# A change to a kernel

A Trainium2 kernel in raw Bass. Each change is traced through the code before it is run; then its result is given, and at the end why.

## The inputs

From the reference program:

~~~python
D_MODEL = 1024
BATCH = 1
SEQ = 256
DEPTH = 2
HEAD_DIM = 64
N_SB_HEADS = 12
SB_WIDTH = N_SB_HEADS * HEAD_DIM
N_MEM_HEADS = 4
MEM_WIDTH = N_MEM_HEADS * HEAD_DIM
MEM_TOKENS = 256
MIX_WIDTH = SB_WIDTH + MEM_WIDTH
POOL_WINDOWS = (2, 4, 8, 16)
N_POOL_GROUPS = len(POOL_WINDOWS)
POOL_WIDTH = SB_WIDTH
POOL_GROUP = POOL_WIDTH // N_POOL_GROUPS
D_FF = -(-8 * D_MODEL // (3 * 256)) * 256
SB_BLOCK = 128
N_A_LAYERS = DEPTH // 2
N_B_LAYERS = DEPTH - N_A_LAYERS
EPS = 1e-6
DEPTH_2 = 1
PLE_DIM = 256
RMS_EPS = 1e-6
A_HEAD_DIM = 64
A_HEADS = D_MODEL // 128
A_WIDTH = A_HEADS * A_HEAD_DIM
MOBA_BLOCK = 256
MOBA_TOPK = 3
Q_CHUNK = 16
REL_BUCKETS = 32
REL_MAX_EXACT = REL_BUCKETS // 2
REL_MAX_DIST = 128
B_HEAD_DIM = 64
B_HEADS = D_MODEL // 128
B_WIDTH = B_HEADS * B_HEAD_DIM
DECAY_RANK = 64
ICLR_RANK = 64
GN_EPS = 64e-5
A_COLS = 4 * A_WIDTH
RW_COLS = 4 * B_WIDTH + DECAY_RANK + ICLR_RANK
IN_COLS = A_COLS + RW_COLS + 2 * D_MODEL
_drawn_inputs = setup_inputs
def setup_inputs(seed=0):
    out = dict(first_inputs(seed))
    for name, value in second_inputs(seed + 1).items():
        if name != "x":
            out[name + "_2"] = value
    return out
def setup_inputs(seed=0):
    import zlib
    import numpy as np
    out = dict(_drawn_inputs(seed))
    spreads = {}
    factors = {'mem_norm': 8.0,
     'b_norm_mix': 6.059,
     'k_k_2': 13.474,
     'ln_x_b_2': 4.283,
     'kv_norm': 3.185,
     'b_norm_ffn': 4.811}
    for name, (base, spread) in spreads.items():
        noise = np.random.default_rng([zlib.crc32(name.encode()), seed]).standard_normal(out[name].shape)
        drawn = base * np.exp(spread * noise) if base else spread * noise
        out[name] = __import__('jax').numpy.asarray(drawn.astype(out[name].dtype))
    for name, factor in factors.items():
        out[name] = (out[name] * factor).astype(out[name].dtype)
    return out
~~~

## The kernel

This version passes the check below. Parts that the changes do not touch are left out, as marked.

~~~python
from contextlib import ExitStack
import numpy as np
import concourse.bass as bass
from concourse import mybir
from concourse.alu_op_type import AluOpType as ALU
ACT = mybir.ActivationFunctionType
F32 = mybir.dt.float32
F32R = mybir.dt.float32r
AX_X = mybir.AxisListType.X
P = 128
D = 1024
T = 256
# ... lines 13 to 22 left out
CHUNK = 64
# ... lines 24 to 78 left out
HEADS_AT = len(MASKS) * CHUNK
CARRY_AT = HEADS_AT + P
N_MASK = CARRY_AT + T
def masks():
    r, c = np.indices((P, CHUNK))
    r = r % CHUNK
# ... lines 85 to 90 left out
    out.append(np.indices((P, T))[1] % CHUNK != 0)
# ... lines 92 to 100 left out
def program(nc, io, out):
    ctx = ExitStack()
    with ctx:
        def sem(name):
            return ctx.enter_context(nc.semaphore(name))
# ... lines 106 to 182 left out
        AM1 = sb("AM1", [P, 2, 4, CHUNK], F32, gram_b)
        LK1 = sb("LK1", [P, 2, 4, CHUNK], F32, gram_b)
        MM1 = sb("MM1", [P, 2, 4, CHUNK], F32, gram_b)
        YM1 = sb("YM1", [P, 2, 4, CHUNK], F32, gram_b)
# ... lines 187 to 189 left out
        MAT1 = sb("MAT1", [P, 2, 4, CHUNK], F32, outer_b)
        SAO1 = sb("SAO1", [P, 2, 4, CHUNK], F32, outer_b)
# ... lines 192 to 218 left out
        AM = sb("AM", [P, 2, 4, CHUNK], F32, gram_a)
        LK = sb("LK", [P, 2, 4, CHUNK], F32, gram_a)
        MM = sb("MM", [P, 2, 4, CHUNK], F32, gram_a)
        YM = sb("YM", [P, 2, 4, CHUNK], F32, gram_a)
        gram_a.close()
        WU = sb("WU", [P, 2, 4, P], F32, mats)
        MAT = sb("MAT", [P, 2, 4, CHUNK], F32, mats)
        SAO = sb("SAO", [P, 2, 4, CHUNK], F32, mats)
        NN = sb("NN", [P, 2, 4, CHUNK], F32, mats)
        MB = sb("MB", [P, 2, 4, CHUNK], F32, mats)
# ... lines 229 to 239 left out
        AMs, LKs, MMs, YMs = (AM, AM1), (LK, LK1), (MM, MM1), (YM, YM1)
# ... lines 241 to 250 left out
        SIG = sb("SIG", [P, 2, 2, T], F32, late)
        late.close()
        front = ctx.enter_context(nc.psum_tensor("ps01", [P, 2, 512], F32))
        ps = [front[:, 0, :], front[:, 1, :]]
        middle = ctx.enter_context(nc.psum_tensor("ps23", [P, 2, 512], F32))
        ps += [middle[:, 0, :], middle[:, 1, :]]
        ps += [ctx.enter_context(nc.psum_tensor(f"ps{i}", [P, 512], F32)) for i in range(4, 6)]
        both = ctx.enter_context(nc.psum_tensor("ps67", [P, 2, 512], F32))
        ps += [both[:, 0, :], both[:, 1, :]]
        PROJ, STAT, LOG, TRA, OUTP = ps[0:2], ps[2], ps[3:5], ps[5], ps[6:8]
        DOWN = OUTP
        GATE_UP = (both, front)
        loaded = [sem(f"loaded{i}") for i in range(SLOTS)]
        vecs_in, x_in, mem_in, group_in = sem("vecs_in"), sem("x_in"), sem("mem_in"), sem("group_in")
        hi_ready, lo_ready = sem("hi_ready"), sem("lo_ready")
        unit_done = sem("unit_done")
        evac_done = sem("evac_done")
        x_done = sem("x_done")
        lower_in = sem("lower_in")
        x_part = sem("x_part")
        xh_ready, xl_ready = sem("xh_ready"), sem("xl_ready")
        mh_ready, ml_ready = sem("mh_ready"), sem("ml_ready")
        hh_ready, hl_ready = sem("hh_ready"), sem("hl_ready")
        eh_ready, el_ready = sem("eh_ready"), sem("el_ready")
        gate_in, silu_done, h_done = sem("gate_in"), sem("silu_done"), sem("h_done")
        sq_done, stat_done, rv_done, rs_done = sem("sq_done"), sem("stat_done"), sem("rv_done"), sem("rs_done")
        const_done = sem("const_done")
        plain_done = sem("plain_done")
        pool_chain, dve_chain, act_chain = sem("pool_chain"), sem("dve_chain"), sem("act_chain")
        att_logits, att_max, att_exp, att_norm = sem("att_logits"), sem("att_max"), sem("att_exp"), sem("att_norm")
        att_turned, att_copied, att_pv, att_out = sem("att_turned"), sem("att_copied"), sem("att_pv"), sem("att_out")
        pads_done, inv_done, pooled_done = sem("pads_done"), sem("inv_done"), sem("pooled_done")
        first_in, second_in, one_in = sem("first_in"), sem("second_in"), sem("one_in")
        mem_next, mem_rest = sem("mem_next"), sem("mem_rest")
        piece_hi, piece_lo = sem("piece_hi"), sem("piece_lo")
        sums_done, squared, rc_done = sem("sums_done"), sem("squared"), sem("rc_done")
        squared_rest = sem("squared_rest")
        grouped_done, grouped_free = sem("grouped_done"), sem("grouped_free")
        sb_z, sb_abs, sb_exp, sb_ln, sb_sp = sem("sb_z"), sem("sb_abs"), sem("sb_exp"), sem("sb_ln"), sem("sb_sp")
        sb_cum, sb_wt, sb_pv, sb_out = sem("sb_cum"), sem("sb_wt"), sem("sb_pv"), sem("sb_out")
        sb_upper, sb_lower, sb_consts = sem("sb_upper"), sem("sb_lower"), sem("sb_consts")
        stored = sem("stored")
        filled, taken = [sem(f"filled{b}") for b in range(8)], [sem(f"taken{b}") for b in range(8)]
        table_stored, table_in = sem("table_stored"), sem("table_in")
        masks_in, low_in, buckets_in, table_done, table_out = (sem("masks_in"), sem("low_in"), sem("buckets_in"),
                                                               sem("table_done"), sem("table_out"))
        bias_in = [sem("bias_in0"), sem("bias_in1")]
        bias_half = bias_in
        h_ready, rsp_done, shifted, tanh_done, cum_done = (sem("h_ready"), sem("rsp_done"), sem("shifted"),
                                                           sem("tanh_done"), sem("cum_done"))
        kk_sq, kk_rv, kk_rn, bon_in, exp_done = sem("kk_sq"), sem("kk_rv"), sem("kk_rn"), sem("bon_in"), sem("exp_done")
        hats_done, own_max, own_exp, own_norm = sem("hats_done"), sem("own_max"), sem("own_exp"), sem("own_norm")
        own_y, yah_ready, yal_ready = sem("own_y"), sem("yah_ready"), sem("yal_ready")
# ... lines 304 to 309 stand in the diff
        y_sq, sum_taken, half_out = sem("y_sq"), sem("sum_taken"), sem("half_out")
        kk_done, rn_done, scan_done, s_ready = sem("kk_done"), sem("rn_done"), sem("scan_done"), sem("s_ready")
        root_in = sem("root_in")
        yb_done, ybh_ready, ybl_ready, merged = sem("yb_done"), sem("ybh_ready"), sem("ybl_ready"), sem("merged")
        y_done, p_in, ph_ready, pl_ready, sig_done, out_ready = (sem("y_done"), sem("p_in"), sem("ph_ready"),
                                                                 sem("pl_ready"), sem("sig_done"), sem("out_ready"))
        table = nc.dram_tensor("bias_table", (8, 2 * T), F32).ap()
        block = ctx.enter_context(nc.Block())
        def need(eng, semaphore, count):
            if not isinstance(count, int) or count > 0:
                eng.wait_ge(semaphore, count)
        def over_units(eng, u0, n, body):
            if n >= 8:
                with eng.Fori(0, n // 4) as i:
                    for j in range(4):
                        body(i * 4 + (u0 + j), (u0 + j) % 4)
                done = n - n % 4
            else:
                done = 0
            for j in range(done, n):
                body(u0 + j, (u0 + j) % 4)
        def width(u):
            return DN_TILES * P if U_DNA <= u < U_DNA + N_DN or U_DNB <= u < U_DNB + N_DN else UNIT
        HEADS = {"mem_a": 0, "mem_b": 4, "own": 8}
        plan = [("consts",), ("mem_in",), ("split", 1), ("mem_sum",), ("split", 2), ("unit_mk", 0), ("x_in",), ("unit_mv", 1),
                ("split", 3), ("x_square",), ("table",), ("x_sum",), ("pads",), ("unit_mk", U_MEMB), ("split", 4),
                ("unit_qm", U_IN), ("split", 5), ("hi", 6)]
        plan += [("unit_pool", U_IN + 1), ("logits", 0), ("logits", 1), ("lo", 6, 0), ("soft", 0), ("soft", 1), ("lo", 6, 1),
                 ("norm", 0), ("norm", 1), ("hi", 7), ("pool", 0)]
        plan += [("unit_pool", U_IN + 2), ("turn", 0), ("logits", 2), ("lo", 7, 0), ("soft", 2), ("lo", 7, 1), ("norm", 2),
                 ("hi", 8), ("pool", 1)]
        plan += [("unit_pool", U_IN + 3), ("pv", 0), ("turn", 1), ("logits", 3), ("lo", 8, 0), ("soft", 3), ("lo", 8, 1),
                 ("norm", 3), ("hi", 9), ("pool", 2)]
        plan += [("unit_mv", U_MVB), ("pv", 1), ("turn", 2), ("lo", 9, 0), ("grouped", 0), ("lo", 9, 1), ("grouped", 1), ("pv", 2),
                 ("turn", 3), ("grouped", 2), ("pv", 3)]
        plan += [("unit_out", U_OUTA + j) for j in range(4)]
        plan += [("xsplit", 0), ("gu", U_GUA), ("down", U_DNA)]
        plan += [("unit_k", K_UNITS[0]), ("stats", 3, 1), ("unit_k", K_UNITS[1]), ("esplit", 0), ("esplit", 1),
                 ("unit_k", K_UNITS[2]), ("unit_qm", M_UNITS[0]), ("log_table",)]
        plan += [("half", Q_UNITS[0], 0), ("blogits", 4), ("blogits", 5), ("half", Q_UNITS[0], 1), ("bnorm", 4), ("bnorm", 5),
                 ("half", V_UNITS[0], 0), ("sbz", 0), ("sblog", 0), ("bturn", 4), ("bturn", 5), ("half", V_UNITS[0], 1), ("sblog", 1)]
        dense = [("half", u, n) for u in (Q_UNITS[1], V_UNITS[1], Q_UNITS[2], V_UNITS[2]) for n in range(2)]
        dense += [("out_part", 0, 0, 0, 6), ("out_part", 0, 1, 0, 6), ("out_part", 1, 0, 0, 3)]
        between = {0: [("bpv", 4), ("bpv", 5)], 2: [("blogits", 6)], 3: [("bnorm", 6)], 4: [("bturn", 6)], 5: [("blogits", 7)],
                   6: [("bnorm", 7)], 7: [("bturn", 7)]}
        for h in range(NSB):
            ahead = h % 2 == 1 and h + 1 < NSB
            plan += [("sbz", h + 1)] if ahead else []
            plan += [("sbcum", h)]
            plan += [("sblog", h + 1)] if ahead else []
            plan += [("sbexp", h)] + between.get(h, []) + ([dense.pop(0)] if h < NSB - 1 else [])
            plan += [("sblog", h + 2)] if ahead else []
# ... lines 362 to 371 left out
        def twice(a):
            return a.unsqueeze(1).to_broadcast([P, 2, T])
# ... lines 374 to 382 left out
        def mask(name, n):
            k = MASKS.index(name) * CHUNK
            return cmask[:, k:k + CHUNK].unsqueeze(1).to_broadcast([P, n, CHUNK])
# ... lines 386 to 394 left out
        for lvl in range(5):
            slots += [both_groups("level_y", lvl), both_groups("level_n", lvl)]
# ... lines 397 to 446 left out
        A_, B_, SIDE = (OUT0, ST), (OUT1, LOG0), (LOG1, TR)
        PAIR = (both, middle)
        OWN_LOG = SIDE
        def gram_banks(g, wave):
            return (A_[g], B_[g]) if wave == 0 else SIDE
# ... lines 452 to 501 left out
        def _(pe):
# ... lines 503 to 573 left out
            def stats(n, cols):
# ... lines 575 to 581 left out
                need(pe, rv_done, n)
# ... lines 583 to 731 left out
            def logits(g):
# ... lines 733 to 737 left out
                need(pe, att_exp, g)
# ... lines 739 to 744 left out
            def turn(g):
                pe.wait_ge(att_norm, g + 1)
                need(pe, att_copied, g)
# ... lines 748 to 759 left out
            def pv(g):
                if g % 2:
                    pe.wait_ge(att_copied, g + 1)
                    need(pe, att_out, g // 2 - 1)
# ... lines 764 to 812 left out
            def out_bank(pair):
                n = PAIRS.index(pair)
                need(pe, sb_out, n - 1)
# ... lines 816 to 822 left out
            def sbz(h):
                pe.wait_ge(evac_done, first_group(max(Q_UNITS[h // 4], K_UNITS[h // 4])) + 1)
                need(pe, sb_wt, h - 1)
# ... lines 826 to 876 left out
            fills = turns()
            def claim(b):
                need(pe, taken[b], fills[b])
                fills[b] += 1
            def holds(b):
                need(pe, taken[b], fills[b])
            taken_at = {}
            def mark(name, *banks):
                taken_at[name] = [(b, fills[b]) for b in banks]
# ... lines 886 to 976 left out
            def to_channels(banks, n0=0):
                for n, b in enumerate(banks):
                    claim(b)
                    for j in range(4):
                        q = 4 * (n0 + n) + j
                        for hh in range(2):
                            w = NR[:, 2 * q + hh:2 * q + hh + 1].to_broadcast([P, HALF])
# ... lines 984 to 1005 left out
            def mturn(h):
# ... lines 1007 to 1014 left out
                turned[h] = fills[b]
# ... lines 1016 to 1028 left out
            def rows_of(par):
                return slice(CHUNK * par, CHUNK * par + CHUNK)
# ... lines 1031 to 1040 left out
            def grams(g, wave):
# ... lines 1042 to 1045 left out
                banks = gram_banks(g, wave)
                for b in banks:
                    claim(b)
                if wave == 0:
                    c_ = SIDE[g]
                    claim(c_)
                    for q in range(4):
                        for par in range(2):
                            r = slice((2 * (q % 2) + par) * CHUNK, (2 * (q % 2) + par + 1) * CHUNK)
                            last = mm(ps[c_][rows_of(1 - par), q * CHUNK:(q + 1) * CHUNK], KK[HALF:P, 2 * g + q // 2, r],
                                      AI[HALF:P, 2 * g + q // 2, r], q == 0)
                    last.then_inc(filled[c_], 1)
                for n, operands_ in enumerate(pairs):
                    for q in range(4):
                        for par in range(2):
                            for hh in range(2):
                                at = 2 * (q % 2) + par
                                w, x = (src[HALF * hh:HALF * hh + HALF, t + 2 * g + q // 2,
                                            off + at * CHUNK:off + (at + 1) * CHUNK] for src, t, off in operands_)
                                last = mm(ps[banks[hh]][rows_of(par), n * T + q * CHUNK:n * T + (q + 1) * CHUNK], w, x,
                                          n == 0 and q == 0)
                                if n == len(pairs) - 1 and q == 3 and par == 1:
                                    last.then_inc(filled[banks[hh]], 1)
                mark(("grams", g, wave), *banks)
            def four(g, col, f, crossed):
                claim(A_[g])
                for q in range(4):
                    c = slice(col + q * CHUNK, col + (q + 1) * CHUNK)
                    for hh in range(2):
                        for par in range(2):
                            r = rows_of(par if hh == 0 or not crossed else 1 - par)
                            o = rows_of(par if hh == 0 or crossed else 1 - par)
                            w, x = f(r, hh, q)
                            last = mm(ps[(A_, B_)[hh][g]][o, c], w, x, q == 0)
                last.then_inc(filled[A_[g]], 1)
            def level_y(g, lvl):
                am, nn = AMs[g], NNs[g]
                if lvl == 0:
                    pe.wait_ge(inverse_done, g + 1)
                    holds(B_[g])
                    four(g, 0, lambda r, hh, q: (am[r, hh, q, :], nn[r, hh, q, :]), False)
                    return
                claim(A_[g])
                for over in (False, True):
                    for q in range(4):
                        c = slice(over * T + q * CHUNK, over * T + (q + 1) * CHUNK)
                        for hh in range(2):
                            for par in range(2):
                                r, o = rows_of(par), rows_of(par if hh == 0 else 1 - par)
                                if over:
                                    last = mm(ps[(A_, B_)[hh][g]][o, c], nn[r, hh, q, :], ident[r, r])
                                else:
# ... lines 1098 to 1103 stand in the diff
                copied("tok", g, 2)
                b = SIDE[g]
                claim(b)
                for n in range(8):
                    hh, q = n // 4, n % 4
                    for par in range(2):
                        r = rows_of(par)
                        last = mm(ps[b][r, n * CHUNK:(n + 1) * CHUNK], LKs[g][r, hh, q, :],
                                  TOKs[g][2][r, q, hh * HALF:(hh + 1) * HALF], n == 0)
                last.then_inc(filled[b], 1)
                mark(("lv", g), b)
            def apply(g):
                holds(A_[g])
                copied("lv", g)
                copied("tok", g, 3)
                nn, rhs = NNs[g], RHSs[g]
                for hh, b in ((0, A_[g]), (1, B_[g])):
                    claim(b)
                    for q in range(4):
                        for par in range(2):
                            r = rows_of(par)
                            last = mm(ps[b][r, q * P:(q + 1) * P], nn[r, hh, q, :], rhs[r, hh, q, :], q == 0)
                    last.then_inc(filled[b], 1)
                if g == 0:
                    for b in SIDE:
                        claim(b)
                for q in range(4):
                    for hh in range(2):
                        for par, b in enumerate(SIDE):
                            r = rows_of(par)
                            c = slice(g * T + q * CHUNK, g * T + (q + 1) * CHUNK)
                            last = mm(ps[b][rows_of(hh), c], rhs[r, hh, q, 0:HALF], nn[r, hh, q, :], g == 0 and q == 0)
                            if g == 1 and hh == 1 and q == 3:
                                last.then_inc(filled[b], 1)
                mark(("apply", g), *SIDE)
            def chunks(g):
                copied("tok", g, 0)
                copied("tok", g, 1)
                a_, b_ = A_[g], B_[g]
                claim(a_)
                claim(b_)
                wu, (tb, tk, tv) = WUs[g], TOKs[g]
                def gain(b, col, r, hh, ctl, q):
                    o = rows_of(hh)
                    return mm(ps[b][o, col + ctl * HALF:col + (ctl + 1) * HALF], wu[r, hh, q, 0:HALF],
                              tb[r, q, hh * HALF:(hh + 1) * HALF])
                def new(b, col, r, hh, ctl, q, first):
                    o, ch = rows_of(hh), slice(hh * HALF, (hh + 1) * HALF)
                    dst = ps[b][o, col + ctl * HALF:col + (ctl + 1) * HALF]
                    mm(dst, tb[r, q, ch], wu[r, hh, q, HALF:P], first, False)
                    return mm(dst, tk[r, q, ch], tv[r, q, ch])
                for ctl in range(2):
# ... lines 1156 to 1164 left out
            def scan(g, c):
                b, col = ((B_[g], 0), (A_[g], P))[c - 2]
# ... lines 1167 to 1191 left out
            def state(g):
                banks = (B_[g], A_[g])
                for b in banks:
                    claim(b)
                y_taken[g], b_taken[g] = fills[A_[g]], fills[B_[g]]
                for ctl in range(2):
                    for i in range(2):
                        for par in range(2):
                            for hh in range(2):
                                c, o = 2 * i + par, rows_of(hh)
                                col = (2 * ctl + i) * CHUNK
                                last = mm(ps[banks[par]][o, col:col + CHUNK], ST8s[g][o, c, ctl, :],
                                          C[o, 2 * g + ctl, 1 + c * CHUNK:1 + (c + 1) * CHUNK], ctl == 0 and i == 0, False)
                last.then_inc(state_done, 1)
            def yt(g):
                banks = (B_[g], A_[g])
# ... lines 1208 to 1210 left out
                def local(w, x, done):
                    for q in range(4):
                        for hh in range(2):
                            for par in range(2):
                                r = rows_of(par)
                                last = mm(ps[banks[par]][rows_of(hh), q * CHUNK:(q + 1) * CHUNK], w(r, hh, q), x(r, hh, q),
# ... lines 1217 to 1222 left out
            def gn(g):
                pe.wait_ge(taken[B_[g]], b_taken[g])
                pe.wait_ge(taken[A_[g]], y_taken[g])
# ... lines 1226 to 1253 left out
            def root():
                pe.wait_ge(rs_done, 8)
                for i in range(2):
                    last = nc.tensor.transpose(STAT[:, i * P:(i + 1) * P], RSC[:, 1, i:i + 1].to_broadcast([P, P]), ident[:, :])
# ... lines 1258 to 1312 left out
        def _(act):
            def split_hi(u, s, n):
# ... lines 1315 to 1321 left out
                nc.scalar.activation(hi[:, s, 0:h], raw[:, s, 0:h], ACT.Copy).then_inc(hi_ready, 1)
                if isinstance(u, int) and u == 1:
                    act.wait_ge(loaded[s], 16)
                nc.scalar.activation(hi[:, s, h:n], raw[:, s, h:n], ACT.Copy).then_inc(hi_ready, 1)
# ... lines 1326 to 1346 left out
            def split_tile(dst, src, gain, ready):
                kw = {"scale": gain} if gain is not None else {}
                nc.scalar.activation(dst, src, ACT.Copy, **kw).then_inc(ready, 1)
            def rstd(n, cols):
                if n == 6:
                    skip(TR)
# ... lines 1353 to 1358 left out
            def mem_in_():
                nc.scalar.preload_act_table_set("sqrt_and_others")
                w = UNIT // 4
                def upper(n, into):
                    c = slice(n * w, (n + 1) * w)
                    nc.scalar.activation(hi[:, 0, c], raw[:, 0, c], ACT.Copy).then_inc(into, 1)
# ... lines 1365 to 1386 left out
            def unit_mv(u):
# ... lines 1388 to 1391 left out
                for i in range(2):
                    last = nc.scalar.activation(MV[:, 0 if u == 1 else 1, i, :], PROJ[g % 2][:, i * T:(i + 1) * T], ACT.Copy,
# ... lines 1394 to 1412 left out
            def gu(u0):
                layer = 0 if u0 == U_GUA else 1
                m0 = N_GU * layer
                def lower_terms(u, s):
                    act.wait_ge(unit_done, u + 1)
                    nc.scalar.activation(GU[:, s % 2, :, :], GATE_UP[(s - u0) % 2][:, :, T:2 * T],
                                         ACT.Copy).then_inc(lower_in, 1)
# ... lines 1420 to 1423 left out
                def hidden(u, s):
# ... lines 1425 to 1431 left out
                    nc.scalar.activation(dst, src, ACT.Copy).then_inc(hh_ready, 1)
# ... lines 1433 to 1439 left out
            def down(u0):
                layer = 0 if u0 == U_DNA else 1
                def half(u, s, n, m):
                    if n:
                        split_hi(u + AHEAD, (s + AHEAD) % 4, n)
                    if m is not None:
# ... lines 1446 to 1451 left out
                        nc.scalar.activation(dst, src, ACT.Copy, scale=gain).then_inc(xh_ready, 1)
# ... lines 1453 to 1469 left out
            def soft(g):
                act.wait_ge(att_max, g + 1)
                need(act, att_turned, g - 1)
# ... lines 1473 to 1476 left out
            def norm(g):
                act.wait_ge(rc_done, g + 1)
                act.wait_ge(att_exp, g + 1)
                for i in range(2):
                    last = nc.scalar.activation(PR[:, g % 2, i, :], PR[:, g % 2, i, :], ACT.Copy, scale=RC[:, g % 2, i:i + 1])
                last.then_inc(att_norm, 1)
            def turn(g):
                act.wait_ge(att_turned, g + 1)
                need(act, att_pv, g - 1)
                nc.scalar.activation(PTS[:, g % 2, :, :], TRA[:, :].rearrange("p (a b) -> p a b", a=2),
                                     ACT.Copy).then_inc(att_copied, 1)
            def pv(g):
                if g % 2:
                    act.wait_ge(att_pv, g + 1)
                    t = SBT + (g % 4) // 2
                    nc.scalar.activation(HH[:, t, :], OUTP[(g // 2) % 2][:, 0:T], ACT.Copy).then_inc(mh_ready, 1)
            def grouped(b):
                act.wait_ge(grouped_done, b + 1)
                bank = (LOG[0], LOG[1], OUTP[0])[b]
                for t in (2 * b, 2 * b + 1):
                    c = VEC["a_scale"] + t
                    nc.scalar.activation(HH[:, t, :], bank[:, (t % 2) * T:(t % 2 + 1) * T], ACT.Copy,
                                         scale=vec[:, c:c + 1]).then_inc(mh_ready, 1)
            def log_table():
                nc.scalar.preload_act_table_set("natural_log_exp_and_others")
                nc.scalar.activation(nones[:, :], ones[:, :], ACT.Copy, scale=-1.0)
                nc.scalar.activation(ntri[:, :], first_tri[:, :], ACT.Copy)
                nc.scalar.activation(unit[:, :], ident[:, :], ACT.Copy)
                nc.scalar.activation(notbefore[:, :], first_mask[:, :], ACT.Copy).then_inc(sb_consts, 1)
            def half(u, n):
# ... lines 1507 to 1510 left out
                nc.scalar.activation(hi[:, v % 4, n * h:(n + 1) * h], raw[:, v % 4, n * h:(n + 1) * h],
                                     ACT.Copy).then_inc(hi_ready, 1)
# ... lines 1513 to 1515 left out
            def bsoft(g):
                act.wait_ge(att_max, g + 1)
                need(act, att_turned, g - 1)
# ... lines 1519 to 1522 left out
            def bturn(g):
                act.wait_ge(att_turned, g + 1)
                need(act, att_pv, g - 1)
                nc.scalar.activation(PTS[:, g % 2, :, :], memory_bank(g)[:, :].rearrange("p (a b) -> p a b", a=2),
                                     ACT.Copy).then_inc(att_copied, 1)
            def bpv(g):
                if g % 2:
                    act.wait_ge(att_pv, g + 1)
                    n = PAIRS.index(f"m{(g - 4) // 2}")
                    nc.scalar.activation(HH[:, tile_of(n), :], OUTP[n % 2][:, 0:T], ACT.Copy).then_inc(mh_ready, 1)
            def sblog(h):
                act.wait_ge(sb_z, h + 1)
                L = LG[:, h % 2, :]
                need(act, sb_sp, h - 1)
# ... lines 1537 to 1541 left out
            def sbexp(h):
                act.wait_ge(sb_cum, h + 1)
                need(act, sb_pv, h - 1)
                nc.scalar.activation(WT[:, h % 2, :], z_bank(h)[:, 0:3 * P], ACT.Exp).then_inc(sb_wt, 1)
            def sbpv(pair):
                act.wait_ge(sb_pv, 2 * pair + 2)
                n = PAIRS.index(f"s{pair}")
                nc.scalar.activation(HH[:, tile_of(n), :], OUTP[n % 2][:, 0:T], ACT.Copy).then_inc(mh_ready, 1)
            fills = turns()
            def full(b):
                fills[b] += 1
                act.wait_ge(filled[b], fills[b])
            def skip(*banks):
                for b in banks:
                    fills[b] += 1
            def split_half(u, half):
                if u < N_UNITS:
# ... lines 1559 to 1561 left out
                    nc.scalar.activation(hi[:, u % 4, half * h:(half + 1) * h], raw[:, u % 4, half * h:(half + 1) * h],
                                         ACT.Copy).then_inc(hi_ready, 1)
# ... lines 1564 to 1586 left out
            def shift_in(part):
# ... lines 1588 to 1590 left out
                need(act, shifted, mixes[0])
                mixes[0] += 1
                for t in range(a, b):
                    c = VEC["mu_shift_2"] + t
                    last = nc.scalar.activation(shifted_to(part, t - a), C[:, t, 0:T], ACT.Copy, scale=vec[:, c:c + 1])
# ... lines 1596 to 1599 left out
            def keys_in():
                act.wait_ge(shifted, 1)
                for dst, f in ((KK, ACT.Copy), (TMP, ACT.Square)):
# ... lines 1603 to 1616 left out
            def low():
                for dst, bias, banks in ((SW, "w0_2", (LOG0, LOG1)), (AI, "a0_2", (OUT0, OUT1))):
                    for n, b in enumerate(banks):
                        full(b)
# ... lines 1621 to 1625 left out
                        low_banks[b] = fills[b]
            def z_silu():
                act.wait_ge(shifted, 5)
                nc.scalar.activation(C[:, 12:16, 1:], C[:, 12:16, 1:], ACT.Silu).then_inc(z_done, 1)
            def kk():
                skip(TR)
                act.wait_ge(kk_rv, 1)
                nc.scalar.activation(NR[:, :], NR[:, :], ACT.Sqrt).then_inc(rn_done, 1)
            def kk_norm():
                skip(LOG0, LOG1)
            def bonus():
                skip(LOG0, LOG1)
            def exps():
                act.wait_ge(cum_done, 1)
                nc.scalar.activation(QA[:, :, :], CUM[:, :, :], ACT.Exp, scale=-DECAY).then_inc(exp_done, 1)
                nc.scalar.activation(ED[:, :, :], CUM[:, :, CHUNK - 1::CHUNK], ACT.Exp, scale=-DECAY).then_inc(exp_done, 1)
                act.wait_ge(exp_done, 2)
                nc.scalar.activation(CUM[:, :, :], CUM[:, :, :], ACT.Exp, scale=DECAY).then_inc(exp_done, 1)
                nc.scalar.activation(SW[:, :, :], SW[:, :, :], ACT.Exp, scale=-DECAY).then_inc(exp_done, 1)
            def mlog(p):
                skip(*OWN_LOG)
            def madd(h):
                act.wait_ge(own_max, h + 1)
                e = h % 2
                for i in range(2):
                    last = nc.scalar.activation(PR[:, e, i, :], PR[:, e, i, :], ACT.Exp,
                                                bias=NM[:, e, i:i + 1], accum_out=SM[:, e, i:i + 1])
                last.then_inc(own_exp, 1)
            def mturn(h):
                b = turn_bank(h)
                if h >= 2:
                    act.wait_ge(filled[SIDE[0]], pv_count[h // 2 - 1])
                full(b)
                nc.scalar.activation(PTS[:, h % 2, :, :], ps[b][:, :].rearrange("p (a b) -> p a b", a=2),
                                     ACT.Copy).then_inc(taken[b], 1)
            pv_count = {}
            def mpv(p):
                fills[SIDE[0]] += 1
                pv_count[p] = fills[SIDE[0]]
            def own_out():
                act.wait_ge(own_y, 4)
                nc.scalar.activation(YAH[:, :, :], ZA[:, :, :], ACT.Copy).then_inc(yah_ready, 1)
            def tok(g, kind):
                b = SIDE[g]
                full(b)
                if kind < 3:
                    nc.scalar.activation(TOKs[g][kind], ps[b][:, :].rearrange("p (q c) -> p q c", q=4),
                                         ACT.Copy).then_inc(taken[b], 1)
                else:
                    src = ps[b][:, :].rearrange("p (q h c) -> p h q c", q=4, h=2)
                    nc.scalar.activation(RHSs[g][:, :, :, 0:HALF], src, ACT.Copy).then_inc(taken[b], 1)
            def grams(g, wave):
                skip(*gram_banks(g, wave), *((SIDE[g],) if wave == 0 else ()))
            def lv(g):
                b = SIDE[g]
                full(b)
# ... lines 1682 to 1688 stand in the diff
                b = A_[g]
                full(b)
                nc.scalar.activation(WUs[g][:, 0, :, :], ps[b][:, :].rearrange("p (q c) -> p q c", q=4),
                                     ACT.Copy).then_inc(taken[b], 1)
                skip(B_[g])
                if g == 0:
                    return
                for par, b in enumerate(SIDE):
                    full(b)
                    for n in range(2):
                        last = nc.scalar.activation(MATs[n].rearrange("p l (i r) t -> p l i r t", r=2)[:, :, :, par, :],
                                                    ps[b][:, n * T:(n + 1) * T].rearrange("p (l i t) -> p l i t", l=2, i=2),
                                                    ACT.Copy)
                    last.then_inc(taken[b], 1)
            def chunks(g):
                skip(A_[g], B_[g])
            def sa(g):
                if g == 0:
                    skip(*SIDE)
            def yt(g):
                for par, b in enumerate((B_[g], A_[g])):
                    full(b)
                    y = KK[:, 2 * g:2 * g + 2, :].rearrange("p l (i r t) -> p l i r t", i=2, r=2)[:, :, :, par, :]
                    nc.scalar.activation(y, ps[b][:, 0:T].rearrange("p (l i t) -> p l i t", l=2, i=2),
                                         ACT.Copy).then_inc(taken[b], 1)
            def gn(g):
                skip(SIDE[g])
            def gn2(g):
                skip(SIDE[g])
                act.wait_ge(gn_rv, g + 1)
                nc.scalar.activation(NR[:, 8 * g:8 * g + 8], NR[:, 8 * g:8 * g + 8], ACT.Sqrt).then_inc(gn_rs, 1)
            def gn3(g):
                skip(SIDE[g])
            def gn4(g):
                act.wait_ge(yb_done, g + 1)
                act.wait_ge(filled[SIDE[0]], pv_count[3])
                nc.scalar.activation(YBH[:, 2 * g:2 * g + 2, :], KK[:, 2 * g:2 * g + 2, :], ACT.Copy).then_inc(ybh_ready, 1)
            def unit_pb(u):
                for half in range(2):
                    j = 2 * (u - U_PB) + half
                    split_half(u + AHEAD, half)
                    act.wait_ge(merged, j + 1)
                    for m in (2 * j, 2 * j + 1):
                        split_tile(XH[:, m, :], SGT[:, m, :], None, xh_ready)
            def p_in_():
                act.wait_ge(p_in, 16)
                act.wait_ge(own_max, 8)
                for k in range(2):
                    split_tile(PH[:, k, :], PIN[:, k, :], None, ph_ready)
            def out2_first():
                ahead(U_OUT2)
                ahead(U_OUT2 + 1)
            def unit_out2(u):
# ... lines 1742 to 1756 left out
            def eup(j):
# ... lines 1758 to 1763 left out
                nc.scalar.activation(E[:, 2 * j:2 * j + 2, :], PROJ[(g + j) % 2][:, :].rearrange("p (a b) -> p a b", a=2),
                                     ACT.Copy).then_inc(evac_done, 1)
# ... lines 1766 to 1779 left out
            def unit_egate(u):
# ... lines 1781 to 1784 left out
                need(act, out_ready, 2 * (j - 1))
# ... lines 1786 to 1813 left out
        def _(dve):
# ... lines 1815 to 1835 left out
            def rstd(n, cols, eps=EPS):
                w = T + 2 if cols else T
                if n == 6:
                    full(TR)
                    dve.sem_inc(stat_done, 1)
                    need(dve, rs_done, n)
# ... lines 1842 to 1846 left out
                need(dve, rs_done, n)
# ... lines 1848 to 2072 left out
            def logits(g):
                dve.wait_ge(att_logits, g + 1)
                link(nc.vector.tensor_reduce(MX[:, g % 2, :], LOG[g % 2][:, :].rearrange("p (a b) -> p a b", a=2), AX_X, ALU.max))
                need(dve, att_exp, g - 1)
# ... lines 2077 to 2105 left out
            def blogits(g):
                dve.wait_ge(att_logits, g + 1)
                link(nc.vector.tensor_reduce(MX[:, g % 2, :], memory_bank(g)[:, :].rearrange("p (a b) -> p a b", a=2), AX_X, ALU.max))
                need(dve, att_exp, g - 1)
# ... lines 2110 to 2126 left out
            def sblog(h):
# ... lines 2128 to 2132 left out
                need(dve, sb_cum, h - 1)
# ... lines 2134 to 2145 left out
            fills = turns()
            def full(b):
                fills[b] += 1
                dve.wait_ge(filled[b], fills[b])
            def skip(*banks):
                for b in banks:
                    fills[b] += 1
# ... lines 2153 to 2244 left out
            def low():
                skip(LOG0, LOG1, OUT0, OUT1)
                low_banks.update({b: fills[b] for b in (LOG0, LOG1)})
# ... lines 2248 to 2256 left out
            def kk():
                full(TR)
                nc.vector.tensor_scalar(NR[:, :], ps[TR][:, 0:16], 1e-24, None, ALU.max).then_inc(taken[TR], 1)
                dve.wait_ge(taken[TR], fills[TR])
                nc.vector.reciprocal(NR[:, :], NR[:, :]).then_inc(kk_rv, 1)
            def kk_norm():
                for n, b in enumerate((LOG0, LOG1)):
                    full(b)
                    k = KK[:, 2 * n:2 * n + 2, :]
                    nc.vector.tensor_tensor(k, halves(ps[b][:, :]), k, ALU.mult).then_inc(taken[b], 1)
                dve.wait_ge(taken[LOG0], fills[LOG0])
                dve.wait_ge(taken[LOG1], fills[LOG1])
# ... lines 2269 to 2278 left out
            def bonus():
                skip(LOG0, LOG1)
                bonus_banks.update({b: fills[b] for b in (LOG0, LOG1)})
# ... lines 2282 to 2298 left out
            def mlog(p):
                skip(*OWN_LOG)
                for e, b in enumerate(OWN_LOG):
                    logit_fill[2 * p + e] = fills[b]
# ... lines 2303 to 2315 left out
                dve.wait_ge(own_exp, h + 1)
                link(nc.vector.reciprocal(RC[:, e, :], SM[:, e, :]))
                for i in range(2):
                    last = nc.vector.tensor_scalar(PR[:, e, i, :], PR[:, e, i, :], RC[:, e, i:i + 1], None, ALU.mult)
                last.then_inc(own_norm, 1)
            turned = {}
            def mturn(h):
                b = turn_bank(h)
                skip(b)
                turned[h] = fills[b]
            def mpv(p):
                b = SIDE[0]
                full(b)
                dve.wait_ge(za_done, p // 2 + 1)
                nc.vector.tensor_tensor(ZA[:, p, :], ps[b][:, 0:T], ZA[:, p, :], ALU.mult).then_inc(own_y, 1)
                dve.wait_ge(own_y, p + 1)
                dve.sem_inc(taken[b], 1)
            def own_out():
                dve.wait_ge(yah_ready, 1)
                lower(YAL[:, :, :], ZA[:, :, :], None, YAH[:, :, :]).then_inc(yal_ready, 1)
            def tok(g, kind):
                skip(SIDE[g])
            def quarters(a):
                return a.rearrange("p (q c) -> p q c", q=4)
            def eighths(a):
                return a.rearrange("p (n c) -> p n c", n=8)
            def flat(a):
                return a.rearrange("p h q c -> p (h q) c")
            def grams(g, wave):
                am, nn, mm = AMs[g], NNs[g], MMs[g]
                if (g, wave) == (1, 0):
                    dve.wait_ge(plain_done, 1)
                parts_ = (((am, "strict_lower"), (nn, "pair_upper")), ((LKs[g], "strict_upper"), (MBs[g], "upper")),
                          ((MCs[g], "upper"),))[wave]
                for hh, b in enumerate(gram_banks(g, wave)):
                    full(b)
                    for n, (dst, name) in enumerate(parts_):
                        last = nc.vector.tensor_tensor(dst[:, hh, :, :], quarters(ps[b][:, n * T:(n + 1) * T]),
                                                       mask(name, 4), ALU.mult)
                    last.then_inc(taken[b], 1)
                if wave == 0:
                    c_ = SIDE[g]
                    full(c_)
                    nc.vector.tensor_tensor(mm[:, 1, :, :], quarters(ps[c_][:, 0:T]), mask("pair_lower", 4),
                                            ALU.mult).then_inc(taken[c_], 1)
                    for b in (*gram_banks(g, 0), c_):
                        dve.wait_ge(taken[b], fills[b])
                    link(nc.vector.tensor_tensor(mm[:, 0, :, :], am[:, 0, :, :], mask("pair_lower", 4), ALU.mult))
                    nc.vector.tensor_tensor(flat(nn), flat(nn), mask("eye", 8), ALU.add)
                    nc.vector.tensor_tensor(flat(mm), flat(mm), mask("eye", 8), ALU.add).then_inc(inverse_done, 1)
            def lv(g):
                skip(SIDE[g])
# ... lines 2368 to 2379 stand in the diff
                    dve.wait_ge(inverse_done, g + 1)
                full(b)
                nn = NNs[g].rearrange("p h q c -> p h (q c)")
                nc.vector.tensor_tensor(nn, nn, PAIR[g][:, :, T:2 * T], ALU.add).then_inc(taken[b], 1)
            def apply(g):
                b = B_[g]
                skip(A_[g])
                full(b)
                nc.vector.tensor_copy(WUs[g][:, 1, :, :], quarters(ps[b][:, :])).then_inc(taken[b], 1)
                if g == 0:
                    skip(*SIDE)
            def decay(g, c):
                return ED[:, 2 * g:2 * g + 2, c - 1:c].to_broadcast([P, 2, HALF])
            def pair(b, col):
                return ps[b][:, col:col + P].rearrange("p (l v) -> p l v", l=2)
            def chunks(g):
                a_, b_ = A_[g], B_[g]
                full(b_)
                nc.vector.memset(ST8s[g][:, 0, :, :], 0.0)
                nc.vector.tensor_tensor(GTs[g][:, 0, :, :], pair(b_, P), mask("eye", 2), ALU.add)
                full(a_)
                nc.vector.tensor_tensor(ST8s[g][:, 1, :, :], pair(a_, 0), decay(g, 1), ALU.mult).then_inc((s_ready, s_ready1)[g], 1)
                nc.vector.tensor_tensor(GTs[g][:, 1, :, :], pair(a_, T), mask("eye", 2), ALU.add)
            def scan(g, c):
                b, col = ((B_[g], 0), (A_[g], P))[c - 2]
                ready = (s_ready, s_ready1)[g]
                dve.wait_ge((scan_done, scan_done1)[g], c - 1)
                nc.vector.tensor_tensor(ST8s[g][:, c, :, :], pair(b, col), decay(g, c), ALU.mult).then_inc(ready, 1)
                dve.wait_ge(ready, c)
                dve.sem_inc(taken[b], 1)
            def sa(g):
                if g == 0:
                    return
                for hh, b in enumerate(SIDE):
                    full(b)
                    for n in range(2):
                        last = nc.vector.tensor_tensor(SAOs[n][:, hh, :, :], quarters(ps[b][:, n * T:(n + 1) * T]),
                                                       WUs[n][:, hh, :, HALF:P], ALU.add)
                    last.then_inc(taken[b], 1)
            def yt(g):
                skip(B_[g], A_[g])
            def gn(g):
                y, b = KK[:, 2 * g:2 * g + 2, :], SIDE[g]
                full(b)
                nc.vector.scalar_tensor_tensor(y, halves(ps[b][:, :]), -1.0 / HALF, y, ALU.mult, ALU.add).then_inc(taken[b], 1)
                dve.wait_ge(taken[b], fills[b])
                nc.vector.tensor_tensor(YQs[g][:, :, :], y, y, ALU.mult).then_inc(gn_sq, 1)
            def gn2(g):
                b, root = SIDE[g], NR[:, 8 * g:8 * g + 8]
                full(b)
                nc.vector.tensor_scalar(root, ps[b][:, 0:8], 1.0 / HALF, GN_EPS, ALU.mult, ALU.add).then_inc(taken[b], 1)
                dve.wait_ge(taken[b], fills[b])
                nc.vector.reciprocal(root, root).then_inc(gn_rv, 1)
            def gn3(g):
                y, b = KK[:, 2 * g:2 * g + 2, :], SIDE[g]
                full(b)
                nc.vector.tensor_tensor(y, y, halves(ps[b][:, :]), ALU.mult).then_inc(taken[b], 1)
                dve.wait_ge(taken[b], fills[b])
# ... lines 2438 to 2449 left out
            def unit_pb(u):
                g = first_group(u)
                for half in range(2):
# ... lines 2453 to 2461 left out
                    nc.vector.tensor_tensor(a, a, b, ALU.add).then_inc(merged, 1)
                    split_half(u + AHEAD, half)
                    dve.wait_ge(merged, j + 1)
# ... lines 2465 to 2480 left out
            def root_column():
                dve.wait_ge(stat_done, 8)
                need(dve, rs_done, 7)
# ... lines 2484 to 2535 left out
        def _(pool):
# ... lines 2537 to 2567 left out
            def squares(n, m, src):
                h = m % 2
                if m == 0:
                    need(pool, stat_done, n)
# ... lines 2572 to 2717 left out
~~~

## The check

Each version is built for the chip and then run in the instruction-level simulator with its race detector on. The run must end, and the outputs must be finite and agree with the reference within bounds. A version can fail by a data race, a semaphore race, a deadlock, NaN or inf, wrong values, a read of memory that it has not written, or a refusal by the build. The simulator fills memory that was never written with NaN and refuses most reads of bytes that still belong to an earlier tile. The race detector takes semaphore waits and drains, with what follows from them, as order. Queue order serves between TensorE's matmuls and transposes, except in the row-tile case below; on another engine it does not order a compute instruction's write after an earlier compute instruction's read, whatever the distance. It also counts as data races, when nothing orders them, two engines on one PSUM bank and 32-partition quadrant, reads included; two matmuls from different row tiles of one tiling mode into one bank and quadrant; and two Pool instructions in which different Q7 cores both read or both write the same 16 partitions, the cores being counted from each operand's start partition. A wait on an engine's compute instruction covers its earlier compute instructions. Most reads of SBUF or PSUM bytes last written under another tensor's name are refused, padding included.

## Change 1, to the kernel above

~~~diff
--- before.py
+++ after.py
@@ -304,6 +304,7 @@
         za_in, za_done, z_done, gates_in, gates_done = (sem("za_in"), sem("za_done"), sem("z_done"), sem("gates_in"),
                                                         sem("gates_done"))
         s_ready1, scan_done1 = sem("s_ready1"), sem("scan_done1")
+        mm_copied = (sem("mm_copied0"), sem("mm_copied1"))
         state_done, inverse_done, gn_sq, gn_rv, gn_rs = (sem("state_done"), sem("inverse_done"), sem("gn_sq"),
                                                          sem("gn_rv"), sem("gn_rs"))
         part_done, rest_done, mixed_in, key_mix = sem("part_done"), sem("rest_done"), sem("mixed_in"), sem("key_mix")
@@ -1098,6 +1099,7 @@
                                     mm(ps[(A_, B_)[hh][g]][o, c], am[r, hh, q, :], nn[r, hh, q, :], q == 0)
                 last.then_inc(filled[A_[g]], 1)
             def level_n(g, lvl):
+                need(pe, mm_copied[g], lvl)
                 four(g, T, lambda r, hh, q: (MMs[g][r, hh, q, :], YMs[g][r, hh, q, :]), True)
             def lv(g):
                 copied("grams", g, 1)
@@ -1682,7 +1684,14 @@
                 nc.scalar.activation(RHSs[g][:, :, :, HALF:P], ps[b][:, :].rearrange("p (h q c) -> p h q c", h=2, q=4),
                                      ACT.Copy).then_inc(taken[b], 1)
             def level_y(g, lvl):
-                skip(A_[g])
+                b = A_[g]
+                if lvl == 0:
+                    skip(b)
+                    return
+                skip(b)
+                act.wait_ge(taken[b], fills[b])
+                nc.scalar.activation(MMs[g].rearrange("p h q c -> p h (q c)"), PAIR[g][:, :, T:2 * T],
+                                     ACT.Copy).then_inc(mm_copied[g], 1)
             def level_n(g, lvl):
                 skip(A_[g])
             def apply(g):
@@ -2368,12 +2377,9 @@
             def level_y(g, lvl):
                 b = A_[g]
                 full(b)
-                merged = nc.vector.tensor_tensor(YMs[g][:, :, :, :], PAIR[g][:, :, 0:T].rearrange("p h (q c) -> p h q c", q=4),
-                                                 mask(f"join{2 << lvl}", 4).unsqueeze(1).to_broadcast([P, 2, 4, CHUNK]), ALU.mult)
-                if lvl == 0:
-                    merged.then_inc(taken[b], 1)
-                    return
-                nc.vector.tensor_copy(MMs[g].rearrange("p h q c -> p h (q c)"), PAIR[g][:, :, T:2 * T]).then_inc(taken[b], 1)
+                nc.vector.tensor_tensor(YMs[g][:, :, :, :], PAIR[g][:, :, 0:T].rearrange("p h (q c) -> p h q c", q=4),
+                                                 mask(f"join{2 << lvl}", 4).unsqueeze(1).to_broadcast([P, 2, 4, CHUNK]),
+                                        ALU.mult).then_inc(taken[b], 1)
             def level_n(g, lvl):
                 b = A_[g]
                 if lvl == 0:
~~~

### Trace

1. The hunks in order.
 - Hunk 1 creates two semaphores, `mm_copied0` and `mm_copied1`.
 - Hunk 2 (TensorE) adds `need(pe, mm_copied[g], lvl)` before the matmuls of `level_n`.
 - Hunk 3 (ScalarE `level_y`): `lvl == 0` still only skips. For `lvl >= 1` it skips, waits on `taken[A_[g]]`, copies `PAIR[g][:, :, T:2 * T]` into `MMs[g]` and increments `mm_copied[g]`.
 - Hunk 4 (VectorE `level_y`): the MM copy goes. The masked multiply into `YMs[g]` now carries the `taken[A_[g]]` increment at every level.

2. Banks. `both` is ps6 and ps7, `middle` is ps2 and ps3. `A_ = (OUT0, ST)` and `B_ = (OUT1, LOG0)`, so with `OUTP = ps[6:8]`, `STAT = ps[2]` and `LOG = ps[3:5]`, `PAIR[0]` is ps6/ps7 and `PAIR[1]` is ps2/ps3. These are the banks that `(A_, B_)[hh][g]` names. `SIDE` is ps4/ps5, outside both pairs.

3. Does TensorE's count on `mm_copied[g]` match the increments? The levels are `range(5)`.
 - lvl 0: no ScalarE copy, and `need` with 0 emits no wait.
 - lvl 1: the copy brings the value to 1, and `level_n` waits for 1.
 - lvl 2: value 2, wait 2.
 - lvl 4: value 4, wait 4.

 Each group has its own semaphore, raised only by ScalarE. The counts agree.

4. Does ScalarE wait for the right fill? Let `taken[A_[g]]` be F when `level_y(g, 1)` begins. TensorE runs `claim(A_[g])`, waits for F and makes its count F+1. VectorE's `full(b)` waits `filled >= F+1`. ScalarE's `skip(b)` takes its own count to F+1, and `act.wait_ge(taken[b], fills[b])` waits for F+1, the value the YM multiply produces. ScalarE's counts at these banks are kept by the same skips as before, and its `apply` uses them in `full(A_[g])`. The wait is met by the YM multiply, not by an older take.

5. Could a later increment meet that wait too? The next increment of `taken[A_[g]]` (F+2) is VectorE's in `level_n(g, lvl)`, after `full(b)`. That fill is signalled by matmuls behind `need(pe, mm_copied[g], lvl)`, which needs the ScalarE copy, itself behind the wait. So F+2 cannot arrive before the wait is passed. There is no semaphore race.

6. PSUM overlap on PAIR banks. The YM multiply reads columns 0:T of both banks, and the ScalarE copy reads T:2T of the same banks. The Trainium skill's page "PSUM — Partial Sum Buffer" says that even two reads by different engines on one bank and quadrant collide. Are these separated? The multiply's completion raises `taken`, and ScalarE waits for it, so they are serial. VectorE's next instruction may be the other group's `level_y`, on the other pair of banks. Its next access to this pair is `level_n` for the same group, after `full(b)`, which follows step 5's chain. That closes the VectorE side.

7. TensorE against the ScalarE read. TensorE's claim of `A_[g]` in `level_n` is now satisfied at F+1, possibly while ScalarE still reads T:2T, exactly where `four(g, T, ...)` writes. The claim alone would not protect it. The added `need` stands before `four`, so at lvl 1..4 the matmuls start after the copy. Both banks are covered, since one ScalarE instruction reads ps6 and ps7 (or ps2 and ps3). At lvl 0 ScalarE reads nothing. Between `level_y` and `level_n` the visible neighbours `lv`, `tok`, `grams` wave 1 and `mpv` use `SIDE`. The definition of `turn_bank` and the slot list after the level pairs are left out; the printed `mturn` claims a bank through its own count, and no printed line places it on a PAIR bank.

8. Who writes MM before each read? lvl 0: VectorE's `grams` writes `mm` with `inverse_done`, and TensorE's `level_y` lvl 0 waits `inverse_done >= g + 1`. lvl 1..4: ScalarE writes MM from transposed NN in T:2T, put there by `nn[r, hh, q, :], ident[r, r]`. TensorE's `last` is the final matmul of the `over` pass, so `filled` covers T:2T; VectorE waits on it and ScalarE on VectorE. All 128 partitions (`rows_of(par)` or `rows_of(1 - par)`, both values) and all four 64-column blocks are written. MM is complete.

9. Write after read on MM. At lvl 2 ScalarE overwrites what TensorE read in `level_n` lvl 1. Those matmuls precede `level_y` lvl 2 on TensorE, whose `filled` leads to VectorE's `taken` and then ScalarE. TensorE matmuls complete in program order by the Trainium skill's page "TensorE: Matmul & The Clock Gate". For lvl 1 the older VectorE writes of MM precede the multiply whose `taken` ScalarE waits for, and a wait covers that engine's earlier instructions. Ordered.

10. YM. TensorE's `level_n` reads YM after `claim(A_[g])`, and the increment now sits directly on the multiply that writes it. Overwriting at the next level follows `filled` of the next `level_y`. Closed.

11. Reuse of the gram space. `gram_a.close()` precedes WU, MAT and SAO, so these may lie on AM, LK, MM and YM. The last new write is ScalarE's lvl 4 copy. TensorE's lvl 4 `level_n` waits `mm_copied[g] >= 4`, and `apply` on TensorE comes afterwards. WU and MAT are written after `full` of banks that `apply` filled, so a MAT or WU write cannot overtake the last MM write or read.

12. Deadlock? ScalarE now blocks at `level_y` until VectorE finishes it. That needs TensorE's `level_y(g, lvl)`, which needs VectorE's `level_n(g, lvl - 1)`, which needs TensorE's `level_n(g, lvl - 1)`, which needs `mm_copied[g]` of the earlier ScalarE copy. Every edge points to an earlier slot or to the same slot on a producer. For group 1 at one level, ScalarE's group 0 copy needs only group 0's multiply. For the attention pieces, `madd` waits `own_max`, and VectorE waits `own_exp`. The dispatch code is left out; with one shared `slots` list no printed wait points forward.

13. Legality. ScalarE may read PSUM and write SBUF. Source and destination are both [128, 2, 256] FP32. The kernel already runs ScalarE over two banks with `GATE_UP[...][:, :, T:2 * T]`. `ACT.Copy` of FP32 is not a table approximation issue here: scale is absent and the same function already makes RHS and TOK operands. SBUF does not grow. The printed semaphores together with two more stay below the 256 on the core, of which some are reserved. The removed local `merged` is not used afterwards in that function.

14. Weighing. The riskiest access is ScalarE's read of `PAIR[g][:, :, T:2 * T]` after `taken` has already released the bank. `need(pe, mm_copied[g], lvl)` closes it against TensorE, and `act.wait_ge(taken[b], fills[b])` against VectorE. The remaining doubt is the unprinted slot list. The forecast is that the version passes with the same values.

Verdict before the run: it passes the check (chance of passing: 92 in 100).

### Result

The version passed the check. It also gave the right result on a Trainium2 chip.

## Why change 1 passed

A near version failed with a data race:

~~~text
PsumBankConflict: PSUM bank conflict (core 0): Activation READ(ps67) and the earlier DVE READ(ps67) both use PSUM bank 6, partitions 0-31, and nothing orders them: the earlier instruction is DVE instruction #745 and engine Activation is only synchronized with DVE instructions through #744.
Prior Instruction I-9596 : DVE TensorTensor wait:S[filled6]>=5 out=[dt.float32@YM_set:[[512, 128], [1, 512]]] in=[dt.float32@ps67_set:[[1024, 128], [512, 2], [1, 256]], dt.float32@cmask_set+384:[[1088, 128], [0, 2], [0, 4], [1, 64]]] op=AluOpType.mult  update:S[taken6]++1
[cut]
~~~

From that version to this one:

~~~diff
--- before.py
+++ after.py
@@ -1689,5 +1689,6 @@
                     skip(b)
                     return
-                full(b)
+                skip(b)
+                act.wait_ge(taken[b], fills[b])
                 nc.scalar.activation(MMs[g].rearrange("p h q c -> p h (q c)"), PAIR[g][:, :, T:2 * T],
                                      ACT.Copy).then_inc(mm_copied[g], 1)
~~~

The place where this could most easily break is the bank pair itself. VectorE's masked multiply reads columns `0:T` of `PAIR[g]`, and ScalarE's new copy reads `T:2 * T` of the same two banks. Both become ready from one event, the `filled[A_[g]]` increment in TensorE's `level_y`.

The deciding rule stands in the check, in the message and in the Trainium skill's PSUM page: two engines on one bank and 32-partition quadrant conflict, two reads included. The page adds that disjoint columns do not help.

The near version had `full(b)` in ScalarE's `level_y`, a wait on `filled` only, the same event that released VectorE. Its message names the VectorE TensorTensor that writes `YM_set` from `ps67_set` with `wait:S[filled6]>=5` and `update:S[taken6]++1`, against an Activation READ of bank 6. The cut message does not print the reader, but the two versions differ only in the wait before the new MM copy, so the reader is that copy.

This version replaces that wait with `skip(b)` and `act.wait_ge(taken[b], fills[b])`. The count is the one that this multiply raises, so the copy follows the multiply's completion.

Since `taken` now frees the bank before the copy has read it, a second line is needed: `need(pe, mm_copied[g], lvl)` keeps TensorE's `four(g, T, ...)` off those columns. It also guards the read of `MMs[g]`. A version without it was not run.

The trace in hindsight. The forecast was right. Step 6 decided it, by ordering the two reads of one bank through `taken`; step 4 showed that the awaited count is this multiply's own, and step 7 that `need(pe, mm_copied[g], lvl)` covers the early release to TensorE. The near version's message confirms step 6's danger. Step 7 rested in part on the left-out `turn_bank` and slot list, step 12 on the left-out dispatch code, and step 11 on an SBUF overlap that the printed lines only make possible. The simulator pass settles those doubts for the checker: no conflict, race or deadlock was met. The chip run gave the right result.

To carry over. When a read of a PSUM bank moves to a second engine while the first engine still reads that bank, check that one of the two engines waits for the other's completion rather than for the shared fill alone. Then check that the next TensorE write into that bank and quadrant, whatever its columns, waits for both readers.
